# A change to a kernel

A Trainium2 kernel in raw Bass. Each change is traced through the code before it is run; then its result is given, and at the end why.

## The inputs

From the reference program:

~~~python
D_MODEL = 1024
BATCH = 1
SEQ = 512
DEPTH = 2
MIX_W = 768
XATT_HEADS = 4
XATT_DH = 64
XATT_W = XATT_HEADS * XATT_DH
MEM_LEN = 256
CONV_K = 3
ML_HEADS = 6
ML_DH = MIX_W // ML_HEADS
CHUNK = 128
D_IN_CONV = 3 * MIX_W + XATT_W
D_IN_MLSTM = 4 * MIX_W + 2 * ML_HEADS + XATT_W
N_CONV = (DEPTH + 1) // 2
N_MLSTM = DEPTH // 2
N_EXPERTS = 32
N_GROUPS = 8
EXPERTS_PER_GROUP = N_EXPERTS // N_GROUPS
TOP_K = 2
D_FF = 512
MOE_BLOCK = 128
ALPHA = (2.0 * DEPTH) ** 0.25
BETA = (8.0 * DEPTH) ** -0.25
LN_EPS = 1e-5
kernel_name = "hybrid_conv_mlstm_xattn_moe_deepnorm"
_drawn_inputs = setup_inputs
def setup_inputs(seed: int = 0) -> dict:
    key = jax.random.key(seed)
    ks = jax.random.split(key, 20)
    f32 = jnp.float32
    nrm = lambda k, s, sc: jax.random.normal(k, s, f32) * sc
    gate_i = nrm(ks[5], (N_MLSTM, ML_HEADS), 0.1)
    gate_f = jax.random.uniform(ks[6], (N_MLSTM, ML_HEADS), f32, 3.0, 6.0)
    return {
        "x": nrm(ks[0], (BATCH, SEQ, D_MODEL), 1.0),
        "mem": nrm(ks[1], (BATCH, MEM_LEN, D_MODEL), 1.0),
        "conv_w_in": nrm(ks[2], (N_CONV, D_MODEL, D_IN_CONV), D_MODEL ** -0.5),
        "conv_w": nrm(ks[3], (N_CONV, CONV_K, MIX_W), CONV_K ** -0.5),
        "mlstm_w_in": nrm(ks[4], (N_MLSTM, D_MODEL, D_IN_MLSTM), D_MODEL ** -0.5),
        "mlstm_gate_b": jnp.concatenate([gate_i, gate_f], axis=-1),
        "mlstm_norm_g": 1.0 + nrm(ks[7], (N_MLSTM, MIX_W), 0.02),
        "w_kv_mem": nrm(ks[8], (DEPTH, D_MODEL, 2 * XATT_W), D_MODEL ** -0.5),
        "w_out": nrm(ks[9], (DEPTH, MIX_W + XATT_W, D_MODEL), (MIX_W + XATT_W) ** -0.5 * BETA),
        "ln1_g": 1.0 + nrm(ks[10], (DEPTH, D_MODEL), 0.02),
        "ln1_b": nrm(ks[11], (DEPTH, D_MODEL), 0.02),
        "ln2_g": 1.0 + nrm(ks[12], (DEPTH, D_MODEL), 0.02),
        "ln2_b": nrm(ks[13], (DEPTH, D_MODEL), 0.02),
        "router_w": nrm(ks[14], (D_MODEL, N_EXPERTS), D_MODEL ** -0.5),
        "router_b": nrm(ks[15], (N_EXPERTS,), 0.01),
        "w_gate": nrm(ks[16], (DEPTH, N_EXPERTS, D_MODEL, D_FF), D_MODEL ** -0.5),
        "w_up": nrm(ks[17], (DEPTH, N_EXPERTS, D_MODEL, D_FF), D_MODEL ** -0.5),
        "w_down": nrm(ks[18], (DEPTH, N_EXPERTS, D_FF, D_MODEL), D_FF ** -0.5 * BETA),
    }
def setup_inputs(seed=0):
    import zlib
    import numpy as np
    out = dict(_drawn_inputs(seed))
    spreads = {}
    factors = {'mlstm_norm_g': 3.743}
    for name, (base, spread) in spreads.items():
        noise = np.random.default_rng([zlib.crc32(name.encode()), seed]).standard_normal(out[name].shape)
        drawn = base * np.exp(spread * noise) if base else spread * noise
        out[name] = __import__('jax').numpy.asarray(drawn.astype(out[name].dtype))
    for name, factor in factors.items():
        out[name] = (out[name] * factor).astype(out[name].dtype)
    return out
~~~

## The kernel

This version passes the check below. Parts that the changes do not touch are left out, as marked.

~~~python
import concourse.bass as bass
from concourse import mybir
from contextlib import ExitStack
F32 = mybir.dt.float32
F32R = mybir.dt.float32r
BF16 = mybir.dt.bfloat16
I32 = mybir.dt.int32
U32 = mybir.dt.uint32
ALU = mybir.AluOpType
ACT = mybir.ActivationFunctionType
AX = mybir.AxisListType
P = 128
D_MODEL = 1024
SEQ = 512
DEPTH = 2
# ... lines 16 to 24 left out
N_EXPERTS = 32
N_GROUPS = 8
PER_GROUP = N_EXPERTS // N_GROUPS
# ... lines 28 to 30 left out
TT = SEQ // P
KT = D_MODEL // P
# ... lines 33 to 38 left out
STREAM = [("gu", 0, 0), ("gu", 0, 1)]
for _e in range(1, N_EXPERTS):
    STREAM += [("gu", _e, 0), ("gu", _e, 1), ("dn", _e - 1, 0)]
# ... lines 42 to 48 stand in the diff
HALVED = 2
class Chain:
    def __init__(self, sem):
        self.sem, self.n = sem, 0
    def bind(self, eng):
        self.eng = eng
    def then(self, ins):
        ins.then_inc(self.sem, 1)
# ... lines 57 to 63 stand in the diff
        def sb(name, shape, dt=F32, at=ctx):
            return at.enter_context(nc.sbuf_tensor(name, shape, dt))
        def sem(name, at=ctx):
# ... lines 67 to 77 left out
        x_sb = sb("x_sb", [P, TT, D_MODEL])
        xT_at = -(-nc.sbuf_base // 32) * 32
        xT = sb("xT", [P, KT, SEQ])
        ident = sb("ident", [P, P])
        future_big = sb("future_big", [P, P])
        before = sb("before", [P, P], BF16)
        ones_bf = sb("ones_bf", [P, P], BF16)
        ones_f = sb("ones_f", [P, P])
        ahead = sb("ahead", [P, PER_GROUP, PER_GROUP])
        zero_bf = sb("zero_bf", [P, 1], BF16)
        row_of_block = sb("row_of_block", [P, BLK])
        down_from_32 = sb("down_from_32", [P, N_EXPERTS])
# ... lines 90 to 93 left out
        stats, mv = sb("stats", [P, TT, 2, 6]), sb("mv", [P, TT, 4])
        eps_col = sb("eps_col", [P, 1])
        smalls_sb = sb("smalls_sb", [P, SMALLS])
        router_sb = smalls_sb[:, 0:256].rearrange("p (k e) -> p k e", k=KT)
        router_bias = smalls_sb[:, 256:288]
        conv_taps = smalls_sb[:, 288:306].rearrange("p (j f) -> p j f", j=3)
# ... lines 100 to 105 stand in the diff
        pos1 = sb("pos1", [P, TT, N_EXPERTS])
        pos_or_none = sb("pos_or_none", [P, TT, N_EXPERTS])
        tok_of_slot = sb("tok_of_slot", [P, N_GROUPS], U32)
        slot_pos, slot_gate = sb("slot_pos", [P, N_GROUPS, PER_GROUP]), sb("slot_gate", [P, N_GROUPS, PER_GROUP])
        gate_of_expert = sb("gate_of_expert", [P, TT, N_EXPERTS])
        most_rows = sb("most_rows", [1, 1], I32)
        bank = [ctx.enter_context(nc.psum_tensor(f"bank{i}", [P, 512], F32)) for i in range(8)]
# ... lines 113 to 119 left out
        dve_chain, act_chain, pool_chain = (Chain(sem(n)) for n in ("dve_chain", "act_chain", "pool_chain"))
# ... lines 121 to 123 left out
        in_w_out = [sem(f"in_w_out{l}") for l in range(DEPTH)]
# ... lines 125 to 127 left out
        in_kv, in_qm = [sem(f"in_kv{l}") for l in range(DEPTH)], sem("in_qm")
# ... lines 129 to 142 left out
        def load_unit(eng, l, n):
            kind, e, h = STREAM[n]
            at = PLACE[n % UNITS]
            eng.dma_start(unit(at), w_pack[l, e, 2 if kind == "dn" else h]).then_inc(in_unit[l][at], 16)
        def load_half(eng, l, n, a):
            kind, e, h = STREAM[n]
            at, z = PLACE[n % UNITS], slice(W_UNIT // 2 * a, W_UNIT // 2 * (a + 1))
            eng.dma_start(unit(at)[:, z], w_pack[l, e, 2 if kind == "dn" else h][:, z]).then_inc(in_unit[l][at], 16)
# ... lines 151 to 157 left out
        class Attention:
            def __init__(self, tag, at, qmT, kT, v, probs, probsT, vec):
                self.qmT, self.kT, self.v, self.probs, self.probsT = qmT, kT, v, probs, probsT
                self.top, self.total, self.inv = vec
                self.scored, self.maxed, self.exped, self.normed, self.turned, self.copied, self.valued, self.out = (
                    sem(f"att_{n}_{tag}", at) for n in ("scored", "maxed", "exped", "normed", "turned", "copied",
# ... lines 164 to 167 left out
            def pe(self, pe, step, p):
# ... lines 169 to 177 left out
                elif step == "T":
                    pe.wait_ge(self.normed, 2 * p + 2)
# ... lines 180 to 195 left out
            def dve(self, dve, step, p):
                if step == "S":
# ... lines 198 to 208 left out
                    for j in range(2):
                        dve.wait_ge(self.exped, 2 * p + j + 1)
                        dve_chain.then(nc.vector.reciprocal(self.inv[:, 4 * j:4 * j + 4], self.total[:, 4 * j:4 * j + 4]))
                        nc.vector.tensor_tensor(self.probs[:, 4 * j:4 * j + 4, :], self.probs[:, 4 * j:4 * j + 4, :],
                                                self.inv[:, 4 * j:4 * j + 4].unsqueeze(2).broadcast_to([P, TT, MEM_LEN]),
                                                ALU.mult).then_inc(self.normed, 1)
# ... lines 215 to 236 left out
        def std_of_tile(act, t, var_ready, std_ready):
            act.wait_ge(var_ready, t + 1)
            nc.scalar.activation(mv[:, t, 3:4], mv[:, t, 1:2], ACT.Sqrt, bias=eps_col[:, :]).then_inc(std_ready, 1)
# ... lines 240 to 247 left out
        def conv_blocks(ph, pad, onehot, ln_rows):
# ... lines 249 to 316 left out
            def conv_pool(pool):
# ... lines 318 to 323 left out
                nc.gpsimd.memset(ones_bf[:, :], 1.0).then_inc(const_ready, 1)
# ... lines 325 to 351 left out
            def conv_sp(sp):
# ... lines 353 to 367 left out
                sp.dma_start(smalls_sb[:, :], smalls).then_inc(in_small, 16)
# ... lines 369 to 372 left out
                sp.dma_start(x_sb[:, :, :], x[0].rearrange("(t p) d -> p t d", p=P)).then_inc(in_x, 16)
# ... lines 374 to 420 left out
            def conv_act(act):
                n = 0
                for st in split_script:
# ... lines 424 to 450 left out
                    else:
                        if kind in on_act:
                            act.wait_ge(projected, n + 1)
                            o = bank[2 + n % UB]
                            if kind == "km":
                                dst, o = kmT0[:, st[2], :], o[:, 0:256]
                            elif kind == "vm":
                                dst, o = vm0[:, st[2], :], o[:, 0:256]
                            elif kind == "qm":
                                dst, o = qmT[:, st[1], :], o[:, :]
                            else:
                                dst, o = cgate[:, st[1] % 2, :], o[:, :]
                                if st[1] >= 2:
                                    act.wait_ge(by_dve, 2 * st[1] - 3)
                            nc.scalar.copy(dst, o).then_inc(by_act, 1)
# ... lines 466 to 543 left out
            mem_l["taken"] = sb(f"taken_{l}", [P, TT, N_EXPERTS + N_GROUPS], BF16, at=at)
            mem_l["gate_parts"] = sb(f"gate_parts_{l}", [P, TT, 3, PER_GROUP], BF16, at=at)
            return mem_l
        def gates_of_picks(mem_l, ready):
            V, then = nc.vector, dve_chain.then
            score, taken, both, total, local, rest, parts = (mem_l[n] for n in (
# ... lines 550 to 560 left out
        def out_blocks(l, ph, mem_l, pad, ln_rows, conv, xgT0, ln2_rows, xturned, xcopied, stored, indexed):
            s = lambda n: sem(f"p1_{n}_{l}", ph)
            score, taken, onehot = mem_l["score"], mem_l["taken"], mem_l["onehot"]
            own = lambda n, *d: sb(f"{n}_{l}", [P, *d], at=ph)
            ln_g, ln_b = ln_rows[:, 0:D_MODEL], ln_rows[:, D_MODEL:2 * D_MODEL]
# ... lines 566 to 569 left out
            gsum, gfirst, top = own("gsum", N_GROUPS), own("gfirst", N_GROUPS), own("top", 2)
            slot1, idx_f, most = own("slot1", TT, N_GROUPS), own("idx_f", N_GROUPS), own("most", 3)
# ... lines 572 to 576 left out
            in_ln, a_done, b_done, half_summed, summed = s("in_ln"), s("a"), s("b"), s("half_summed"), s("summed")
            turned, copied, routed, scaled_logit, scored = s("turned"), s("copied"), s("routed"), s("logit"), s("scored")
            var_ready, std_ready, inv_ready, normed = s("var"), s("std"), s("inv"), s("normed")
            chosen, counted, first_marked, marked, coded = s("chosen"), s("counted"), s("first"), s("marked"), s("coded")
            CODE_BANK, FIRST_BANK, T_BANK, GW_BANK = bank[1], bank[2:4], bank[6:8], bank[6]
            CODES, PICKED, POS_AT = 2 + PER_GROUP, N_EXPERTS + N_GROUPS, 256
# ... lines 583 to 586 left out
            pos_of = lambda t: bank[t % 2][:, POS_AT:POS_AT + PICKED]
            totals = CODE_BANK[:, POS_AT:POS_AT + PICKED]
            def out_sp(sp):
                if conv:
                    conv["taps_done"](sp)
                for row, dst in ((ln1_g, ln_g), (ln1_b, ln_b)):
                    sp.dma_start(dst[:, :], row[l].unsqueeze(0).broadcast_to([P, D_MODEL])).then_inc(in_ln, 16)
# ... lines 594 to 601 left out
                for t in range(TT - 1):
# ... lines 603 to 605 left out
                    sp.wait_ge(normed, t + 1)
                    sp.dma_start(x1_dram[l].rearrange("(t p h) d -> p t (h d)", t=TT, h=2)[:, t, :],
                                 x_sb[:, t, :]).then_inc(stored, 16)
# ... lines 609 to 615 stand in the diff
                    (w_hi, w_lo), (h_hi, h_lo) = ((a[:, k, :] for a in w_half[n]), (a[:, k, t * P:(t + 1) * P] for a in h_half))
                    for i, (a, b) in enumerate(((h_hi, w_hi), (h_lo, w_hi), (h_hi, w_lo))):
                        if first and i == 0:
# ... lines 619 to 621 left out
                def rests(t):
                    if t == 2:
                        pe.wait_ge(summed, 1)
# ... lines 625 to 631 left out
                def mains(t, ks, parts):
                    for k in ks:
                        for w in parts:
                            last = nc.tensor.matmul(second_bank(t)[:, :], h_half[0][:, k, t * P:(t + 1) * P], w[:, k, :],
                                                    start=False, stop=(k == KT - 1 and w is parts[-1] and w_half[1][0] in parts))
                    if ks[-1] == KT - 1:
                        last.then_inc(b_done if w_half[1][0] in parts else rests_read, 1)
# ... lines 639 to 645 left out
                def turn(t, b):
                    if b == 0:
                        pe.wait_ge(half_summed, t + 1)
                    else:
                        pe.wait_ge(summed, t + 1)
# ... lines 651 to 658 left out
                def route(t, b):
                    pe.wait_ge(copied, 2 * t + b + 1)
                    if b == 0 and t < 2:
                        pe.wait_ge(half_summed, t + 1)
                    elif b == 0:
                        pe.wait_ge(first_marked, t - 1)
                    for k in range(4 * b, 4 * b + 4):
                        last = nc.tensor.matmul(logits_of(t), turned_x[t % 2][:, k, :],
                                                gw[:, 0, k, :], start=(k == 0), stop=(k == KT - 1))
                    if b:
                        last.then_inc(routed, 1)
                def count(t):
                    pe.wait_ge(chosen, t + 1)
                    for q in range(t + 1):
# ... lines 673 to 682 stand in the diff
                    else:
                        pe.wait_ge(half_summed, 3)
# ... lines 685 to 691 stand in the diff
                                                first_rows[:, t, :, :].rearrange("p j r -> p (j r)"),
                                                start=False, stop=(t == TT - 1 and c == 3))
                    if t == TT - 1:
                        last.then_inc(xturned, 1)
# ... lines 696 to 728 left out
                route(1, 0)
                route(1, 1)
                w_hi, w_lo = w_half[1]
                mains(2, range(KT), (w_hi, w_lo))
# ... lines 733 to 756 stand in the diff
            def code_rows(pe):
                for t in range(TT):
                    pe.wait_ge(marked, t + 1)
                    for g in range(N_GROUPS):
# ... lines 761 to 766 left out
            def out_act(act):
                def turned_in(t, b):
                    act.wait_ge(turned, 2 * t + b + 1)
                    if t >= 2:
                        act.wait_ge(routed, t - 1)
                    nc.scalar.copy(turned_x[t % 2][:, 4 * b:4 * b + 4, :],
                                   T_BANK[b][:, :].rearrange("p (k s) -> p k s", k=4)).then_inc(copied, 1)
# ... lines 774 to 788 left out
                for k in range(KT):
                    nc.scalar.copy(w_half[1][0][:, k, :], w_raw[1][:, k, :]).then_inc(hi_ready, 1)
                sqrt_next()
# ... lines 792 to 800 stand in the diff
                for h in range(2):
                    act.wait_ge(xturned, h + 1)
                    if h == 0:
# ... lines 804 to 810 stand in the diff
                then = dve_chain.then
                V = nc.vector
                def residual(o, t, n, done):
                    half = x_sb[:, t, n * 512:(n + 1) * 512]
                    V.scalar_tensor_tensor(half, half, ALPHA, o[:, :], ALU.mult, ALU.add).then_inc(done, 1)
                def finish_sum(t):
# ... lines 817 to 819 left out
                    dve.wait_ge(summed, t + 1)
                    then(V.bn_stats(stats[:, t, 1, :], xt[:, 512:1024]))
                    V.bn_aggr(m[:, 0:2], stats[:, t, :, :]).then_inc(var_ready, 1)
                def shift(t):
                    xt, m = x_sb[:, t, :], mv[:, t, :]
                    dve.wait_ge(var_ready, t + 1)
                    dve.wait_ge(turned, 2 * t + 2)
                    V.scalar_tensor_tensor(xt, xt, m[:, 0:1], ln_g[:, :], ALU.subtract, ALU.mult)
                    dve.wait_ge(std_ready, t + 1)
                    V.reciprocal(m[:, 2:3], m[:, 3:4]).then_inc(inv_ready, 1)
                def scale(t):
# ... lines 831 to 836 stand in the diff
                    if t:
                        dve.wait_ge(scored, t)
                    V.scalar_tensor_tensor(logit[:, :], logits_of(t), mv[:, t, 2:3],
                                           shares[:, 1, :], ALU.mult, ALU.add).then_inc(scaled_logit, 1)
                def choose(t):
                    in_groups = lambda a: a.rearrange("p (g j) -> p g j", j=PER_GROUP)
# ... lines 843 to 847 left out
                    then(V.tensor_tensor(lead[:, :, :, :], lead[:, :, :, :],
                                         ahead[:, :, :].unsqueeze(1).broadcast_to([P, N_GROUPS, PER_GROUP, PER_GROUP]), ALU.is_gt))
                    then(V.tensor_reduce(in_groups(rank[:, :]), lead[:, :, :, :], AX.X, ALU.add))
                    then(V.scalar_tensor_tensor(best[:, :], rank[:, :], 1.5, sel[:, :], ALU.is_lt, ALU.mult))
                    then(V.tensor_reduce(gsum[:, :], in_groups(best[:, :]), AX.X, ALU.add))
                    then(V.tensor_reduce(top[:, 0:1], gsum[:, :], AX.X, ALU.max))
# ... lines 854 to 872 stand in the diff
                    if not conv:
                        V.tensor_tensor(w_half[0][1][:, k, :], w_raw[0][:, k, :], w_half[0][0][:, k, :], ALU.subtract)
                    V.tensor_tensor(h_half[1][:, k, :], headsT[:, k, :], h_half[0][:, k, :], ALU.subtract).then_inc(lo_ready, 1)
# ... lines 876 to 890 left out
                V.scalar_tensor_tensor(gw[:, 0, :, :], shares[:, 0, :].unsqueeze(1).broadcast_to([P, KT, N_EXPERTS]), -1.0 / D_MODEL,
                                       gw[:, 0, :, :], ALU.mult, ALU.add).then_inc(gw_ready, 1)
                for t in range(TT):
                    dve.wait_ge(half_summed, t + 1)
                    V.bn_stats(stats[:, t, 0, :], x_sb[:, t, 0:512])
                dve.wait_ge(in_ln, 32)
                for t in range(TT):
# ... lines 898 to 911 stand in the diff
                    V.tensor_tensor(onehot[:, t, :, :], slot1[:, t, :].unsqueeze(2).broadcast_to([P, N_GROUPS, SLOTS]),
                                    row1_of_slot[:, :].unsqueeze(1).broadcast_to([P, N_GROUPS, SLOTS]),
                                    ALU.is_equal).then_inc(marked, 1)
                dve.wait_ge(coded, 1)
                codes = CODE_BANK[:, 0:N_GROUPS * TT * CODES].rearrange("p (g t c) -> p g t c", t=TT, c=CODES)
                then(V.tensor_reduce(idx_f[:, :], codes[:, :, :, 0:2], AX.XY, ALU.add))
                V.tensor_scalar(tok_of_slot[:, :], idx_f[:, :], -1.0, float(SEQ), ALU.mult, ALU.add).then_inc(indexed, 1)
# ... lines 919 to 937 left out
        def expert_phase(l, mem_l):
# ... lines 939 to 941 left out
            with ph:
                s = lambda n: sem(f"{n}_{l}", ph)
# ... lines 944 to 950 left out
                ln_g, ln_b = ln_rows[:, 0:D_MODEL], ln_rows[:, D_MODEL:2 * D_MODEL]
# ... lines 952 to 960 left out
                gathered, scattered = ([s(f"p2_{n}{i}") for i in range(3)] for n in ("gathered", "scattered"))
                picked, xturned, xcopied, gu_done, activated, hid_done = (
                    s("p2_" + n) for n in ("picked", "xturned", "xcopied", "gu_done", "activated", "hid_done"))
# ... lines 964 to 971 stand in the diff
                back = [s(f"p3_back{t}") for t in range(TT)]
                ln_spread, ln_copied = s("p2_ln_spread"), s("p2_ln_copied")
                turned, copied, w1_hi = s("p3_turned"), s("p3_copied"), s("p3_w1_hi")
# ... lines 975 to 977 left out
                LN_BANK = (bank[7], bank[5])
# ... lines 979 to 991 left out
                with nc.Block() as block:
                    @block.sync
                    def _(sp):
# ... lines 995 to 1000 left out
                        def vacated(place):
                            unit_free(max(n for n in range(len(STREAM)) if PLACE[n % UNITS] == place))
# ... lines 1003 to 1010 stand in the diff
                            unit_free(n - UNITS)
                            load_half(sp, l, n, 1)
# ... lines 1013 to 1015 left out
                        for i, e in enumerate((LAST - 1, LAST)):
                            at, _ = place_of("dn", e)
# ... lines 1018 to 1021 left out
                        if not last_layer:
# ... lines 1023 to 1025 left out
                            sp.wait_ge(gu_done, 2 * N_EXPERTS)
# ... lines 1027 to 1032 left out
                        for i in range(3):
                            sp.wait_ge(scattered[i], 16 * len(range(i, N_GROUPS, 3)))
                        if not last_layer:
                            for t in range(TT):
                                sp.dma_start(x_sb[:, t, :], x2_dram[t * P:(t + 1) * P, :]).then_inc(back[t], 16)
# ... lines 1038 to 1040 left out
                    def _(pool):
# ... lines 1042 to 1055 left out
                        for g in range(N_GROUPS):
                            pool.wait_ge(normed, g + 1)
# ... lines 1058 to 1065 left out
                    def _(pe):
# ... lines 1067 to 1079 left out
                        def gate_up(e, halves=(0, 1)):
                            if e >= 2:
                                pe.wait_ge(hid_done, e - 1)
                            for h in halves:
# ... lines 1084 to 1091 left out
                                    if c == 1 and 2 * e + h < HALVED:
                                        last.then_inc(half_read, 1)
                                last.then_inc(gu_done, 1)
# ... lines 1095 to 1106 stand in the diff
                                pe.wait_ge(hcopied, e)
                            if e >= 2:
                                pe.wait_ge(gcopied, e // 2)
                            for c in range(2):
                                last = nc.tensor.transpose(H_BANK[:, c * P:(c + 1) * P], hid[e % 2][:, c * P:(c + 1) * P], ident[:, :])
# ... lines 1112 to 1138 left out
                        def combine(e):
# ... lines 1140 to 1144 left out
                            elif j == 0:
                                pe.wait_ge(acc_read, g)
# ... lines 1147 to 1150 left out
                            last.then_inc(combined, 1)
# ... lines 1152 to 1203 left out
                        if not last_layer:
                            def turn_back(t):
                                pe.wait_ge(back[t], 16)
                                if t == 0:
                                    pe.wait_ge(acc_read, N_GROUPS)
# ... lines 1209 to 1234 left out
                    def _(act):
# ... lines 1236 to 1240 left out
                        def put_out(e):
                            act.wait_ge(y_done, e + 1)
                            if e >= 2:
                                act.wait_ge(combined, e - 1)
                            nc.scalar.copy(y[e % 2][:, :], Y_BANK[e % 2][:, :]).then_inc(y_copied, 1)
                        def std(g):
                            act.wait_ge(var_ready, g + 1)
                            nc.scalar.activation(mv[:, g % TT, 3:4], mv[:, g % TT, 1:2], ACT.Sqrt,
                                                 bias=eps_col[:, :]).then_inc(std_ready, 1)
# ... lines 1250 to 1253 left out
                        def ln_in(i, dst):
                            for n in range(2):
                                act.wait_ge(ln_spread, 2 * i + n + 1)
                                nc.scalar.copy(dst[:, 512 * n:512 * n + 512], LN_BANK[n][:, :]).then_inc(ln_copied, 1)
# ... lines 1258 to 1270 left out
                        if not last_layer:
                            for i in range(4):
                                act.wait_ge(kv_done, i + 1)
                                nc.scalar.copy((kmT if i < 2 else vm)[:, i % 2, :], bank[2 + i][:, 0:256]).then_inc(kv_copied, 1)
                                if i < W1_EARLY:
                                    act.wait_ge(in_w[0], 16)
                                    act.wait_ge(gu_done, 2 * N_EXPERTS)
# ... lines 1278 to 1285 left out
                    def _(dve):
# ... lines 1287 to 1289 left out
                        def mark_rows(g):
# ... lines 1291 to 1295 left out
                            V.tensor_tensor(pick[g % 2], slot_pos[:, g, :].unsqueeze(2).broadcast_to([P, PER_GROUP, BLK]),
                                            row1_of_block[:, :].unsqueeze(1).broadcast_to([P, PER_GROUP, BLK]),
                                            ALU.is_equal).then_inc(picked, 1)
# ... lines 1299 to 1306 left out
                        def copy_gates(q):
                            dve.wait_ge(gturned, q + 1)
                            dve.wait_ge(hturned, 2 * q + 2)
                            if q >= 2:
                                dve.wait_ge(combined, 2 * q - 2)
# ... lines 1312 to 1327 left out
                        def finish(g):
                            x, m = xg[g % 3], mv[:, g % TT, :]
                            dve.wait_ge(combined, PER_GROUP * (g + 1))
# ... lines 1331 to 1333 left out
                            last.then_inc(acc_read, 1)
                            dve.wait_ge(acc_read, g + 1)
                            V.bn_stats(stats[:, g % TT, 0, :], x[:, 0:512])
                            then(V.bn_stats(stats[:, g % TT, 1, :], x[:, 512:1024]))
                            V.bn_aggr(m[:, 0:2], stats[:, g % TT, :, :]).then_inc(var_ready, 1)
                            dve.wait_ge(var_ready, g + 1)
# ... lines 1340 to 1342 left out
                            dve.wait_ge(std_ready, g + 1)
                            then(V.reciprocal(m[:, 2:3], m[:, 3:4]))
                            V.scalar_tensor_tensor(x, x, m[:, 2:3], ln_b, ALU.mult, ALU.add).then_inc(normed, 1)
# ... lines 1346 to 1351 left out
                        for e in range(N_EXPERTS):
# ... lines 1353 to 1356 left out
                            if e == 0:
                                dve.wait_ge(gates_coded, 1)
                                V.tensor_reduce(slot_gate[:, :, :], ACC[0][:, 0:N_GROUPS * TT * 3 * PER_GROUP].rearrange(
                                    "p (g t j) -> p g j t", t=3 * TT, j=PER_GROUP), AX.X, ALU.add).then_inc(gates_read, 1)
# ... lines 1361 to 1389 left out
        def later_blocks(l, ph, x1_rows, to_rows, ln_g, ln_b, scattered, acc_read):
            s = lambda n: sem(f"later_{n}_{l}", ph)
# ... lines 1392 to 1407 left out
            combined, added, in_gu1, in_dn1, gated_half, code_summed = (
                s(n) for n in ("combined", "added", "in_gu", "in_dn", "gated_half", "code_summed"))
            again, scaled, var_ready, std_ready, normed, put = (
                s(n) for n in ("again", "scaled", "var", "std", "normed", "put"))
            def turns(eng, step, begin=None, before=None, after=None):
                top = eng.value_load(most_rows[0:1, 0:1], min_val=0, max_val=SEQ)
# ... lines 1414 to 1430 left out
            def later_sp(sp):
                def before():
                    for i in range(3):
                        sp.wait_ge(scattered[i], 16 * len(range(i, N_GROUPS, 3)))
                    for t in range(TT):
                        sp.dma_start(x_sb[:, t, :], x1_rows[t * P:(t + 1) * P, :]).then_inc(again, 16)
                def step(e, n, b):
                    sp.wait_ge(y_done, n + 1)
                    for h, done in ((0, in_gu1), (1, in_gu1), (2, in_dn1)):
                        sp.dma_start(unit(3 + h), w_pack[l, bass.ds(e, 1), h].rearrange("o p x -> p (o x)")).then_inc(done, 16)
                def after():
                    for t in range(TT):
                        sp.wait_ge(normed, t + 1)
                        sp.dma_start(to_rows[t * P:(t + 1) * P, :], x_sb[:, t, :]).then_inc(put, 16)
                    sp.wait_ge(put, 16 * TT)
                turns(sp, step, before=before, after=after)
            def later_pool(pool):
                def step(e, n, b):
                    pool.wait_ge(xturned, n + 1)
                    pool.wait_ge(code_read, n + 1)
                    nc.gpsimd.tensor_tensor(rows_idx, idx, no_rows, ALU.add).then_inc(indexed, 1)
# ... lines 1452 to 1455 left out
            def later_pe(pe):
                def before():
                    pe.wait_ge(acc_read, N_GROUPS)
                    for free in (y_done, xturned, combined):
                        pe.sem_inc(free, 1)
                def step(e, n, b):
# ... lines 1462 to 1502 left out
                    for t in range(TT):
# ... lines 1504 to 1507 left out
                        last.then_inc(combined, 1)
# ... lines 1509 to 1517 left out
            def later_dve(dve):
                V = nc.vector
                def before():
# ... lines 1521 to 1523 left out
                    V.tensor_scalar(pos_or_none[:, :, :], pos1[:, :, :], -1.0, None, ALU.add).then_inc(scaled, 1)
                    dve.wait_ge(scaled, 1)
                    dve.wait_ge(again, 16 * TT)
                def begin(b):
                    V.tensor_scalar(later_rows, later_rows, float(BLK), None, ALU.add).then_inc(moved, 1)
                def step(e, n, b):
                    col = lambda a: a[:, :, bass.ds(e, 1)].broadcast_to([P, TT, BLK])
                    dve.wait_ge(moved, b + 1)
                    dve.wait_ge(combined, 4 * n + 1)
                    V.tensor_tensor(mark, col(pos_or_none), later_rows.unsqueeze(1).broadcast_to([P, TT, BLK]),
                                    ALU.is_equal).then_inc(marked, 1)
# ... lines 1535 to 1541 left out
                    V.tensor_reduce(code[64:128, :], bank[1][64:128, 0:2], AX.X, ALU.add).then_inc(code_summed, 1)
                    dve.wait_ge(code_summed, n + 1)
                    V.tensor_tensor(idx, code, half_of_row[:, :], ALU.add).then_inc(code_read, 1)
# ... lines 1545 to 1554 left out
                    for t in range(TT):
                        dve.wait_ge(combined, 4 * n + t + 2)
# ... lines 1557 to 1579 left out
        def mlstm_phase():
# ... lines 1581 to 1583 left out
            with ph:
# ... lines 1585 to 1598 left out
                row = lambda i: headsT[0:ML_HEADS, i, :]
# ... lines 1600 to 1683 left out
                with nc.Block() as block:
                    @block.gpsimd
                    def _(pool):
# ... lines 1687 to 1694 left out
                    def _(sp):
# ... lines 1696 to 1710 left out
                    def _(pe):
# ... lines 1712 to 1773 left out
                    def _(act):
                        act_chain.bind(act)
                        then = act_chain.then
                        def take_out(m):
                            what, n, b, _ = results[m]
# ... lines 1779 to 1795 left out
                        def gate_rows():
# ... lines 1797 to 1803 left out
                            nc.scalar.activation(decay_out[64:64 + ML_HEADS, :], b_row, ACT.Exp, scale=-1.0).then_inc(rows_ready, 1)
                        m = 0
                        for st in split_script:
# ... lines 1807 to 1811 left out
                            elif kind == "E":
                                c = st[1]
                                act.wait_ge(compared, c + 1)
                                nc.scalar.activation(ex[c], ex[c], ACT.Exp, scale=-1.0).then_inc(exped, 1)
# ... lines 1816 to 1835 left out
                    def _(dve):
# ... lines 1837 to 1840 left out
                        for st in split_script:
# ... lines 1842 to 1868 left out
                            elif kind == "gates":
# ... lines 1870 to 1899 left out
                                V.tensor_tensor(b_row, b_row, top_row, ALU.add).then_inc(m_ready, 1)
# ... lines 1901 to 1912 left out
        def cell_phase(ph, locals_of):
# ... lines 1914 to 1923 left out
            w_hi, w_lo, o_done, o_out = s("w_hi"), s("w_lo"), s("o_done"), s("o_out")
# ... lines 1925 to 1934 left out
            with nc.Block() as block:
                @block.sync
                def _(sp):
# ... lines 1938 to 1941 left out
                def _(pool):
# ... lines 1943 to 1946 left out
                def _(pe):
# ... lines 1948 to 2048 left out
                def _(act):
# ... lines 2050 to 2065 left out
                    nc.scalar.copy(by_2(o_half[3][0]), last_raw).then_inc(w_hi, 1)
# ... lines 2067 to 2080 left out
                def _(dve):
# ... lines 2082 to 2175 left out
                    dve.wait_ge(w_hi, 1)
# ... lines 2177 to 2191 left out
        for l in range(DEPTH):
            route = ExitStack()
            expert_phase(l, route_memory(l, route))
            route.close()
# ... lines 2196 to 2202 stand in the diff
    from concourse.bass_utils import run_bass_kernel_spmd as _run
    nc = _bacc.Bacc("TRN2", target_bir_lowering=False, num_devices=1, dynamic_dma_scratch_size=4096)
# ... lines 2205 to 2211 stand in the diff
    laid['conv_slabs'] = _np.stack([_np.stack([conv_w[:, :, j * MIX_W + f * P:j * MIX_W + (f + 1) * P] for j in (1, 2, 0)], axis=1)
                                    for f in range(MIX_W // P)]).reshape(MIX_W // P, P, 3 * KT * P)
    laid['conv_qm'] = conv_w[:, :, 3 * MIX_W:].reshape(P, KT * XATT_W)
    ml_w = by_partition(given['mlstm_w_in'][0])
    laid['mlstm_w_in'] = _np.concatenate([ml_w[:, :, 512 * i:512 * (i + 1)].reshape(P, KT * 512) for i in range(6)]
# ... lines 2217 to 2219 left out
    laid['w_out'] = _np.stack([by_partition(w).reshape(P, KT, 2, 512).transpose(0, 2, 1, 3).reshape(P, -1) for w in given['w_out']])
    small = _np.zeros((P, SMALLS), _np.float32)
    small[:, 0:256] = by_partition(given['router_w']).reshape(P, -1)
    small[:, 256:288] = given['router_b'][None, :]
    small[:, 288:306] = given['conv_w'][0].reshape(3, MIX_W // P, P).transpose(2, 0, 1).reshape(P, -1)
# ... lines 2225 to 2231 stand in the diff
    pack = _np.empty((DEPTH, N_EXPERTS, 3, P, W_UNIT), _np.float32)
    gu = pack[:, :, 0:2].reshape(DEPTH, N_EXPERTS, 2, P, 4, 2, 2, 256)
    for m, name in enumerate(('w_gate', 'w_up')):
        w = _np.asarray(inputs[name]).reshape(DEPTH, N_EXPERTS, 2, 4, P, 2, 256)
# ... lines 2236 to 2249 left out
~~~

## The check

Each version is built for the chip and then run in the instruction-level simulator with its race detector on. The run must end, and the outputs must be finite and agree with the reference within bounds. A version can fail by a data race, a semaphore race, a deadlock, NaN or inf, wrong values, a read of memory that it has not written, or a refusal by the build. The simulator fills memory that was never written with NaN and refuses most reads of bytes that still belong to an earlier tile. The race detector takes semaphore waits and drains, with what follows from them, as order. Queue order serves between TensorE's matmuls and transposes, except in the row-tile case below; on another engine it does not order a compute instruction's write after an earlier compute instruction's read, whatever the distance. It also counts as data races, when nothing orders them, two engines on one PSUM bank and 32-partition quadrant, reads included; two matmuls from different row tiles of one tiling mode into one bank and quadrant; and two Pool instructions in which different Q7 cores both read or both write the same 16 partitions, the cores being counted from each operand's start partition. A wait on an engine's compute instruction covers its earlier compute instructions. Most reads of SBUF or PSUM bytes last written under another tensor's name are refused, padding included.

## Change 1, to the kernel above

~~~diff
--- before.py
+++ after.py
@@ -42,7 +42,7 @@
 STREAM += [("dn", N_EXPERTS - 1, 0)]
 SLOTS = 128
 BIG = 1e30
-SMALLS = 352
+SMALLS = 384
 GATE_ROWS = 96 + ML_HEADS
 PLACE = (0, 1, 2, 5, 4, 6, 8, 7, 3, 9)
 EARLY = (0, 0)
@@ -57,7 +57,7 @@
         self.n += 1
         self.eng.wait_ge(self.sem, self.n)
 def build_trunk(nc, x, xT_in, memT_in, conv_slabs, conv_qm, mlstm_w_in, smalls, w_kv_mem, w_out,
-                ln1_g, ln1_b, ln2_g, ln2_b, w_pack, out):
+                ln1_g, ln1_b, w_pack, out):
     ctx = ExitStack()
     with ctx:
         phase_sems = []
@@ -100,6 +100,7 @@
         norm_g_sb = smalls_sb[:, 306:312]
         gate_bias = smalls_sb[0:32 + ML_HEADS, 312:313]
         ln1_cols = smalls_sb[:, 320:352].rearrange("p (m l k) -> p m l k", m=2, l=DEPTH)
+        ln2_cols = smalls_sb[:, 352:384].rearrange("p (m l k) -> p m l k", m=2, l=DEPTH)
         kv_sb = sb("kv_sb", [P, 2, 512])
         kmT, vm = (kv_sb[:, i, :].rearrange("p (j m) -> p j m", j=2) for i in range(2))
         slot_code = sb("slot_code", [P, TT, 2 + PER_GROUP], BF16)
@@ -609,7 +610,7 @@
                 sp.wait_ge(b_done, TT)
                 for n in (8, 9):
                     load_unit(sp, l, n)
-                sp.wait_ge(normed, TT)
+                sp.wait_ge(normed, TT + 1)
             def out_pe(pe):
                 first_ks = range(KT if conv else 6)
                 def project(o, n, t, k, first=False):
@@ -673,10 +674,6 @@
                         last = nc.tensor.matmul(pos_of(t), before[:, :] if q == t else ones_bf[:, :],
                                                 taken[:, q, :], start=(q == 0), stop=(q == t))
                     last.then_inc(counted, 1)
-                def keep_busy(n):
-                    pe.wait_ge(summed, 2)
-                    for _ in range(n):
-                        nc.tensor.matmul(bank[5][:, :], ones_bf[:, :], zero_bf[:, :].broadcast_to([P, 512]), start=True, stop=True)
                 def clear_first(h):
                     if h:
                         pe.wait_ge(summed, TT)
@@ -685,7 +682,7 @@
                     nc.tensor.matmul(FIRST_BANK[h][:, :], ones_bf[:, :], zero_bf[:, :].broadcast_to([P, 512]), start=True, stop=False)
                 def pick_first(t, h):
                     pe.wait_ge(first_marked, t + 1)
-                    pe.wait_ge(normed, t + 1)
+                    pe.wait_ge(normed, t + h + 1 if t == TT - 1 else t + 1)
                     for c in range(4):
                         at = 512 * h + c * P
                         last = nc.tensor.matmul(FIRST_BANK[h][:, c * P:(c + 1) * P], x_sb[:, t, at:at + P],
@@ -733,24 +730,23 @@
                 mains(3, range(KT), (w_lo,))
                 count(1)
                 turn(2, 1)
+                route(2, 0)
+                route(2, 1)
                 turn(3, 0)
                 mains(3, range(0, 4), (w_hi,))
-                route(2, 0)
-                route(2, 1)
-                mains(3, range(4, 6), (w_hi,))
                 route(3, 0)
-                mains(3, range(6, KT), (w_hi,))
-                keep_busy(8)
+                mains(3, range(4, KT), (w_hi,))
+                clear_first(0)
+                pick_first(0, 0)
+                pick_first(1, 0)
                 count(TT - 2)
-                clear_first(0)
                 turn(TT - 1, 1)
                 clear_first(1)
-                pick_first(0, 0)
+                pick_first(0, 1)
                 route(TT - 1, 1)
-                pick_first(0, 1)
-                for t in (1, 2):
-                    for h in range(2):
-                        pick_first(t, h)
+                pick_first(1, 1)
+                for h in range(2):
+                    pick_first(2, h)
                 count(TT - 1)
                 for h in range(2):
                     pick_first(TT - 1, h)
@@ -792,9 +788,11 @@
                 turned_in(0, 0)
                 for t in range(TT):
                     turned_in(t, 1)
-                    if t < TT - 1:
+                    if t < TT - 2:
                         turned_in(t + 1, 0)
                     std_of_tile(act, t, var_ready, std_ready)
+                    if t == TT - 2:
+                        turned_in(t + 1, 0)
                     squash(t)
                     if t < TT - 1:
                         sqrt_next()
@@ -804,7 +802,7 @@
                         act.wait_ge(b_done, TT)
                     nc.scalar.copy(xgT0[:, 4 * h:4 * h + 4, :],
                                    FIRST_BANK[h][:, :].rearrange("p (c r) -> p c r", c=4)).then_inc(xcopied, 1)
-                act.wait_ge(normed, TT)
+                act.wait_ge(normed, TT + 1)
                 act.dma_start(x1_dram[l].rearrange("(t p h) d -> p t (h d)", t=TT, h=2)[:, TT - 1, :],
                               x_sb[:, TT - 1, :]).then_inc(stored, 16)
             def out_dve(dve):
@@ -831,6 +829,11 @@
                     xt = x_sb[:, t, :]
                     dve.wait_ge(inv_ready, t + 1)
                     V.scalar_tensor_tensor(xt, xt, mv[:, t, 2:3], ln_b[:, :], ALU.mult, ALU.add).then_inc(normed, 1)
+                def scale_half(t, n):
+                    z = slice(512 * n, 512 * n + 512)
+                    dve.wait_ge(inv_ready, t + 1)
+                    V.scalar_tensor_tensor(x_sb[:, t, z], x_sb[:, t, z], mv[:, t, 2:3], ln_b[:, z],
+                                           ALU.mult, ALU.add).then_inc(normed, 1)
                 def scale_logits(t):
                     dve.wait_ge(routed, t + 1)
                     dve.wait_ge(inv_ready, t + 1)
@@ -854,19 +857,20 @@
                     then(V.scalar_tensor_tensor(gfirst[:, :], gsum[:, :], top[:, 0:1], down_from_32[:, 0:N_GROUPS],
                                                 ALU.is_equal, ALU.mult))
                     then(V.tensor_reduce(top[:, 1:2], gfirst[:, :], AX.X, ALU.max))
-                    then(V.tensor_scalar(gsum[:, :], down_from_32[:, 0:N_GROUPS], top[:, 1:2], None, ALU.is_equal))
-                    V.tensor_copy(taken[:, t, N_EXPERTS:PICKED], gsum[:, :])
+                    then(V.tensor_scalar(taken[:, t, N_EXPERTS:PICKED], down_from_32[:, 0:N_GROUPS], top[:, 1:2], None, ALU.is_equal))
                     V.scalar_tensor_tensor(in_groups(taken[:, t, 0:N_EXPERTS]), in_groups(rank[:, :]), 1.5,
-                                           gsum[:, :].unsqueeze(2).broadcast_to([P, N_GROUPS, PER_GROUP]),
+                                           taken[:, t, N_EXPERTS:PICKED].unsqueeze(2).broadcast_to([P, N_GROUPS, PER_GROUP]),
                                            ALU.is_lt, ALU.mult).then_inc(chosen, 1)
                 def place(t):
                     dve.wait_ge(counted, t + 1)
                     dve.wait_ge(chosen, t + 1)
                     pos = pos_of(t)
                     then(V.scalar_tensor_tensor(pos1[:, t, :], pos[:, 0:N_EXPERTS], 1.0, taken[:, t, 0:N_EXPERTS], ALU.add, ALU.mult))
-                    V.scalar_tensor_tensor(slot1[:, t, :], pos[:, N_EXPERTS:PICKED], 1.0, taken[:, t, N_EXPERTS:PICKED], ALU.add, ALU.mult)
                     V.tensor_tensor(first_rows[:, t, :, :], pos1[:, t, 0:2].unsqueeze(2).broadcast_to([P, 2, BLK]),
                                     row1_of_block[:, :].unsqueeze(1).broadcast_to([P, 2, BLK]), ALU.is_equal).then_inc(first_marked, 1)
+                def slots(t):
+                    then(V.scalar_tensor_tensor(slot1[:, t, :], pos_of(t)[:, N_EXPERTS:PICKED], 1.0, taken[:, t, N_EXPERTS:PICKED],
+                                                ALU.add, ALU.mult))
                 dve.wait_ge(in_w_out[0] if l == 0 else in_w_out1, 16)
                 for k in range(KT if conv else 6):
                     dve.wait_ge(hi_ready, k + 1)
@@ -898,14 +902,21 @@
                     finish_sum(t)
                     if t:
                         place(t - 1)
+                        if t < TT - 1:
+                            slots(t - 1)
                     shift(t)
-                    if t < TT - 1:
+                    if t < TT - 2:
                         scale(t)
                     scale_logits(t)
+                    if t == TT - 2:
+                        scale(t)
                     if t == TT - 1:
-                        scale(t)
+                        scale_half(t, 0)
                     choose(t)
                 place(TT - 1)
+                scale_half(TT - 1, 1)
+                for t in (TT - 2, TT - 1):
+                    slots(t)
                 dve.wait_ge(first_marked, TT)
                 for t in range(TT):
                     V.tensor_reduce(slot_code[:, t, 2:CODES], pos1[:, t, :].rearrange("p (g j) -> p j g", j=PER_GROUP), AX.X, ALU.max)
@@ -964,8 +975,8 @@
                 hturned, hcopied, y_done, y_copied = (s("p2_" + n) for n in ("hturned", "hcopied", "y_done", "y_copied"))
                 gates_split, gates_coded, gates_read, gated_ready, gturned, gcopied = (
                     s("p2_" + n) for n in ("gates_split", "gates_coded", "gates_read", "gated", "gturned", "gcopied"))
-                combined, acc_read, var_ready, std_ready, normed, in_ln = (
-                    s("p2_" + n) for n in ("combined", "acc_read", "var", "std", "normed", "in_ln"))
+                combined, acc_read, var_ready, std_ready, normed = (
+                    s("p2_" + n) for n in ("combined", "acc_read", "var", "std", "normed"))
                 last_dn = [s(f"p2_last_dn{i}") for i in range(2)]
                 half_read = s("p2_half_read")
                 in_unit[l] = [s(f"in_unit_{i}") for i in range(UNITS)]
@@ -1003,8 +1014,6 @@
                         if l == 0:
                             conv_sp(sp)
                         out_sp(sp)
-                        for row, dst in ((ln2_g, ln_g), (ln2_b, ln_b)):
-                            sp.dma_start(dst[0:1, :], row[l].unsqueeze(0)).then_inc(in_ln, 16)
                         for n in range(UNITS, UNITS + HALVED):
                             sp.wait_ge(half_read, n - UNITS + 1)
                             load_half(sp, l, n, 0)
@@ -1095,12 +1104,13 @@
                                 if e == 0 and h == 0:
                                     code_rows(pe)
                         def spread_ln(i):
-                            row, n = (ln_g, ln_b)[i // 2], i % 2
-                            pe.wait_ge(in_ln, 32)
+                            m, n = i // 2, i % 2
                             if i >= 2:
                                 pe.wait_ge(ln_copied, i - 1)
-                            nc.tensor.matmul(LN_BANK[n][:, :], ones_f[0:1, :], row[0:1, 512 * n:512 * n + 512],
-                                             start=True, stop=True).then_inc(ln_spread, 1)
+                            for j in range(4):
+                                last = nc.tensor.transpose(LN_BANK[n][:, j * P:(j + 1) * P],
+                                                           ln2_cols[:, m, l, 4 * n + j:4 * n + j + 1].broadcast_to([P, P]), ident[:, :])
+                            last.then_inc(ln_spread, 1)
                         def turn_hidden(e):
                             pe.wait_ge(hid_done, e + 1)
                             if e:
@@ -2196,7 +2206,7 @@
             if l == 0:
                 mlstm_phase()
 _INS = ['x', 'xT', 'memT', 'conv_slabs', 'conv_qm', 'mlstm_w_in', 'smalls', 'w_kv_mem', 'w_out',
-        'ln1_g', 'ln1_b', 'ln2_g', 'ln2_b', 'w_pack']
+        'ln1_g', 'ln1_b', 'w_pack']
 def kernel(**inputs):
     import numpy as _np
     import concourse.bacc as _bacc
@@ -2205,7 +2215,7 @@
     given = {name: _np.asarray(a) for name, a in inputs.items()}
     def by_partition(a):
         return a.reshape(KT, P, -1).transpose(1, 0, 2)
-    laid = {name: given[name] for name in ('x', 'ln1_g', 'ln1_b', 'ln2_g', 'ln2_b')}
+    laid = {name: given[name] for name in ('x', 'ln1_g', 'ln1_b')}
     laid['xT'] = by_partition(given['x'][0].T).reshape(P, KT * SEQ)
     laid['memT'] = by_partition(given['mem'][0].T).reshape(P, KT * MEM_LEN)
     conv_w = by_partition(given['conv_w_in'][0])
@@ -2225,7 +2235,7 @@
     small[:, 306:312] = given['mlstm_norm_g'][0].reshape(ML_HEADS, P).T
     for j in range(2):
         small[32 * j:32 * j + ML_HEADS, 312] = given['mlstm_gate_b'][0][j * ML_HEADS:(j + 1) * ML_HEADS]
-    for i, name in enumerate(('ln1_g', 'ln1_b')):
+    for i, name in enumerate(('ln1_g', 'ln1_b', 'ln2_g', 'ln2_b')):
         at = 320 + DEPTH * KT * i
         small[:, at:at + DEPTH * KT] = given[name].reshape(DEPTH, KT, P).transpose(2, 0, 1).reshape(P, -1)
     laid['smalls'] = small
~~~

### Trace

1. The hunks, in order.
- `SMALLS` 352→384; arguments `ln2_g`, `ln2_b` dropped; new view `ln2_cols = smalls_sb[:, 352:384]`.
- `out_sp`: final wait on `normed` becomes `TT + 1`.
- `out_pe`: `keep_busy` (bank[5]) removed; `pick_first` waits `normed` at `t + h + 1` for t=3; steps reordered (T_BANK = banks 6, 7; FIRST_BANK = banks 2, 3; banks 0, 1).
- `out_act`: `turned_in(3, 0)` moves behind `std_of_tile(2)`; store waits `normed` 5.
- `out_dve`: new `scale_half`; `choose` writes `taken[:, t, 32:40]` directly; the `slot1` write moves to new `slots`; loop reordered.
- Expert phase: `in_ln` and its two row DMAs removed; `spread_ln` becomes four transposes per call into LN_BANK (banks 7, 5).
- Host: `small` gets four LayerNorm arrays.

2. Layout. `at = 320 + 16*i` gives 320, 336, 352, 368, each 16 wide, ending at 384. Each array is stored (l, k) per partition, matching "p (m l k)" with m=0 for g. Growth is 128 bytes per partition; no sum needed.

3. `spread_ln`. Input `ln2_cols[:, m, l, k]` broadcast gives in[p, c] = row[128k+p]; the transpose gives out[c, p] = row[128k+p], at columns 128j+p with k = 4n+j, so bank n holds elements 512n..512n+511 on every partition. Values are right; the fp32 output is a 4-byte PSUM write, and nothing accumulates. `smalls_sb` is written under that name by the DMA on `in_small`; no TensorE wait on it is printed, but that DMA dates from the first phase, which feeds `gw`. The Trainium skill does not say whether a zero-step transpose input is accepted. `ln_spread` still counts one per call, and `ln_copied >= i - 1` means for i=2 that copy 1 of bank 7 is done. The dropped `in_ln` wait guarded only the removed rows.

4. `normed` counts. scale(0)=1, scale(1)=2, scale(2)=3, scale_half(3,0)=4, scale_half(3,1)=5. `pick_first(3,0)` waits 4 and reads columns 0..511; `pick_first(3,1)` waits 5. Both `TT + 1` waits are met by 5. `out_sp`'s loop waits 1..3 for t=0..2. One engine increments, so the counts are unambiguous. `choose(3)` and `place(3)` touch no `x_sb`.

5. `choose`. The `tensor_scalar` into `taken[:, t, 32:40]` is wrapped in `then`, so the next instruction reads it after a wait; `chosen` covers both writes. 0/1 values are exact in bf16.

6. Deadlock search. VectorE order: finish_sum(2), place(1), slots(1), shift(2), scale_logits(2), scale(2), choose(2), finish_sum(3), place(2), shift(3), scale_logits(3), scale_half(3,0), choose(3), place(3), scale_half(3,1), slots(2), slots(3). TensorE: route(2,0) needs `copied` 5 and `first_marked` 1; route(2,1) needs `copied` 6 from turned_in(2,1), which needs turn(2,1), already issued. turn(3,0) gives `turned` 7; ScalarE runs std(2), then turned_in(3,0) (`turned` 7, `routed` 2), `copied` 7. route(3,0) needs that and `first_marked` 2 from place(1), which needs count(1), issued. mains(3, 4..7) gives `b_done` 4. clear_first(0), pick_first(0,0), pick_first(1,0) need `half_summed` 3, `first_marked` 2, `normed` 2, all given earlier. count(2) needs choose(2), which needs `routed` 3 and squash(2); both are reachable. turn(3,1) needs `summed` 4, after `b_done` 4. No cycle appears.

7. Banks 0 and 1 hold `pos_of(t)` at columns 256..295 of bank[t % 2]. The definition of `logits_of` is left out; the waits in `route` (`first_marked, t - 1` for t≥2) release the bank that place(t-2) reads, which is bank[t % 2]. Before the change, the `slot1` instruction stood ahead of the one that increments `first_marked`, so that wait covered every read of `pos`. Is the moved read still covered?

8. slots(0). It runs in trip t=1 directly after place(0), that is after `first_marked` becomes 1, and reads bank[0][:, 288:296]. The next TensorE writes to bank 0 are route(2,0) (if `logits_of(2)` lies there) and count(2). route(2,0) waits `copied` 5 and `first_marked` 1. `copied` 5 is turned_in(2,0), issued by ScalarE in trip t=1 after turned_in(1,1) and before std(1). Its waits: `turned` 5, `routed` 1. So the ScalarE chain reaches VectorE through var_ready 1, squash(0), and through TensorE's earlier waits. Does TensorE wait on anything later than slots(0) before route(2,0)? The printed order has `count(1)`, `turn(2, 1)`, then `route(2, 0)`. count(1) waits `chosen` 2, from choose(1), which follows slots(0) on VectorE; a wait covers earlier instructions. This suspicion closes on `pe.wait_ge(chosen, t + 1)`.

9. slots(1). Trip t=2: finish_sum(2), place(1) (`first_marked` 2), slots(1) reading bank[1]. The next writer is route(3,0), waiting `first_marked` 2 and `copied` 7. TensorE's earlier waits reach `summed` 3, before finish_sum(2)'s statistics. `copied` 7 is turned_in(3,0), now after std(2), which waits `var_ready` 3, incremented in finish_sum(2), before place(1). So neither covers slots(1). turn(3,0) waits `half_summed` 4, from the residuals that precede the tile loop. `routed` comes from TensorE. squash(2) would cover it, through `scaled_logit` 3, but turned_in(3,0) is placed before squash(2). mains(3, 0..3) prints no waits. Nothing printed orders slots(1) before route(3,0).

10. Is the bank shared? route(3,0) starts its group into `logits_of(3)` with `start=(k == 0)`. Its wait on `first_marked` 2 in the passing code protects only what place(1) touches in PSUM, bank[1], since `pos_of(1)` is its sole PSUM operand; `turned_x` and `gw` are not touched by place. The wait points to logits sharing bank[t % 2]. The Trainium skill's page "PSUM — Partial Sum Buffer" states that two engines on one bank and quadrant collide even at disjoint columns. VectorE's read of bank[1][:, 288:296] and TensorE's write into bank 1 are then unordered: a data race. slots(1) follows `first_marked` 2 immediately, the same moment route(3,0) may be released.

11. Remaining places. slots(2) and slots(3) run last: bank 0 was last written by count(2), and bank 1 by count(3), both covered by `counted`. `code_rows` writes bank 1 after `marked`, which follows them. `slot1` reads now follow a `then`. Whether count(3) writes more into these banks is in left-out lines. T_BANK[0]: turn(3,0) follows route(2,1), which waited `copied` 6; turn(3,1) follows `copied` 7, above the 6 that frees bank 7. clear_first(0) moved earlier keeps its `half_summed` 3 wait, but lost cover from `keep_busy`'s `summed` 2; turn(2,1) waits `summed` 3, which covers more. Which tiles use banks 2 and 3 is left out.

12. Weighing. Layout, counts and waits close, and no deadlock shows. A build refusal of the broadcast transpose has no supporting rule. The open fault is slots(1) reading bank 1 after the `first_marked` increment that route(3,0) relies on, with no later VectorE instruction in TensorE's chain of waits; the detector judges by waits, so it holds on every schedule, in layer 0 already. The forecast is a data race on PSUM bank 1.

Verdict before the run: it fails with a data race (chance of passing: 17 in 100).

### Result

The version failed with a data race.

~~~text
PsumBankConflict: PSUM bank conflict (core 0): PE WRITE(bank1) and the earlier DVE READ(bank1) both use PSUM bank 1, partitions 0-31, and nothing orders them: the earlier instruction is DVE instruction #171 and engine PE is only synchronized with DVE instructions through #170.
Prior Instruction I-4482 : DVE TensorScalarPtr out=[dt.float32@slot1_0_set+8:[[32, 128], [1, 8]]] in=[dt.float32@bank1_set+288:[[512, 128], [1, 8]], 1, dt.bfloat16@taken_0_set+72:[[160, 128], [1, 8]]] op0=AluOpType.add reverse0=False op1=AluOpType.mult reverse1=False apply_transpose=False is_tensor_scalar_addr=False is_scalar_tensor_tensor=True is_tensor_tensor_scan=False negate_second_output=False  update:S[dve_chain]++1
Current Instruction I-1613 :  PE Matmult wait:S[p1_first_0]>=2 out=[dt.float32@bank1_set:[[512, 128], [1, 32]]] in=[dt.float32@gw_0_set:[[512, 128], [1, 32]], dt.float32@pad_0_set+1024:[[2560, 128], [1, 128]]] start_tensor_calc=True stop_tensor_calc=False tile_size=(128, 128) tile_position=(0, 0) 
  Fi
~~~

## Trying a fix

Steps 9 and 10 found it: DVE #171 is `slots(1)` (`slot1` +8, `bank1` +288), one past #170, while Matmult I-1613, `route(3, 0)`, waits `first` 2. The read needs covering before that increment. `slots(2)` and `slots(3)` likewise trail `normed` 5; likely expert writes need them covered.

~~~diff
--- before.py
+++ after.py
@@ -867,4 +867,6 @@
                     pos = pos_of(t)
                     then(V.scalar_tensor_tensor(pos1[:, t, :], pos[:, 0:N_EXPERTS], 1.0, taken[:, t, 0:N_EXPERTS], ALU.add, ALU.mult))
+                    if t == 1:
+                        slots(t)
                     V.tensor_tensor(first_rows[:, t, :, :], pos1[:, t, 0:2].unsqueeze(2).broadcast_to([P, 2, BLK]),
                                     row1_of_block[:, :].unsqueeze(1).broadcast_to([P, 2, BLK]), ALU.is_equal).then_inc(first_marked, 1)
@@ -903,5 +905,5 @@
                     if t:
                         place(t - 1)
-                        if t < TT - 1:
+                        if t == 1:
                             slots(t - 1)
                     shift(t)
@@ -915,7 +917,7 @@
                     choose(t)
                 place(TT - 1)
-                scale_half(TT - 1, 1)
                 for t in (TT - 2, TT - 1):
                     slots(t)
+                scale_half(TT - 1, 1)
                 dve.wait_ge(first_marked, TT)
                 for t in range(TT):
~~~

`slots(1)` now stands ahead of the `first_marked` increment to 2, so the wait of `route(3, 0)` covers it; `slots(0)` keeps its cover by `chosen` 2. `slots(2)` and `slots(3)` precede `normed` 5, which `pick_first(3, 1)` awaits before any expert matmul. Each slot row is still written once, no count changes and no new wait on another engine arises. What remains is a hidden fault in unprinted bank use or in the broadcast transpose of `spread_ln`. Chance of passing: 77 in 100.

The patched version passed the check.

The pass shows that the patched version orders the bank 1 accesses that this run executed; it was not run on a chip. Moving `slots(1)` cures the fault, at the cost of its deferral. The last hunk guesses at left-out lines, was not tested alone and adds order that no run showed to be needed: `slots(2)` and `slots(3)` now delay `normed` 5. Another place, not run: a wait on `inv_ready` 3 in `route(3, 0)`, since `shift(2)` follows `slots(1)` on VectorE; it would keep the deferral.

## Why change 1 failed

The rule comes from the check and from the Trainium skill, "PSUM — Partial Sum Buffer": two engines on one bank and quadrant collide even at disjoint columns. Before the change the `slot1` instruction stood inside `place`, ahead of the increment. That page says a chip raises `PSUM_COLLISION` and colliding reads mostly return wrong data (less so for small footprints), so a run on a chip can go wrong when the two accesses overlap.

The trace in hindsight. The forecast was right. Steps 9 and 10 decided it, and they hold. One sentence of step 11 is false: `count` is printed in full, partly in the diff, and writes only `pos_of(t)`, so nothing about `count(3)` is left out.

Step 10 inferred the bank of `logits_of(3)`, whose definition is left out; the message confirms it. Step 9 relied on printed waits only; "only synchronized with DVE instructions through #170" confirms that no left-out wait covered the read. Step 3 guessed TensorE's cover for the `smalls_sb` DMA, and step 11 rested on left-out lines for banks 2 and 3. The build accepted the broadcast transpose, and the patched version keeps it, the `normed` counts and the reordering of TensorE's steps, which settles those doubts for the simulator.

To carry over. When a PSUM access is moved past an increment that another engine's next access to the same bank waits on, look for another wait that still covers it. `slots(0)` has one, `chosen` 2; `slots(1)` had none. Compare by bank and quadrant, not by column.
